# A change to a kernel

A Trainium2 kernel in raw Bass. Each change is traced through the code before it is run; then its result is given, and at the end why.

## The inputs

From the reference program:

~~~python
D_MODEL = 1024
BATCH = 1
SEQ = 256
DEPTH = 1
GRID_W = 64
CTX_LEN = 256
HEAD_DIM = 64
N_Q_HEADS = 8
N_KV_HEADS = 2
Q_PER_KV = N_Q_HEADS // N_KV_HEADS
ATTN_WIDTH = N_Q_HEADS * HEAD_DIM
KV_WIDTH = N_KV_HEADS * HEAD_DIM
WINDOW = 128
BLOCK = 128
ROPE_BASE = 10000.0
ROPE_PAIRS = HEAD_DIM // 4
CONV_WIDTH = D_MODEL // 2
CONV_K = 3
PEER_HEADS = 8
PEER_KEY_DIM = 256
PEER_N_KEYS = 128
PEER_N_EXPERTS = PEER_N_KEYS * PEER_N_KEYS
PEER_TOPK = 16
PEER_CHUNK = 128
N_MOD = 6
EPS = 1e-6
NEG_INF = -1e30
PROJ_SIZES = (ATTN_WIDTH, KV_WIDTH, KV_WIDTH, CONV_WIDTH, CONV_WIDTH, CONV_WIDTH, D_MODEL, D_MODEL)
PROJ_WIDTH = sum(PROJ_SIZES)
PROJ_SPLITS = tuple(int(s) for s in np.cumsum(PROJ_SIZES)[:-1])
KV_START = ATTN_WIDTH
KV_END = ATTN_WIDTH + 2 * KV_WIDTH
CHUNK = 64
N_META = 16
Q_BLOCK = 128
MLA_HEADS = 8
MLA_Q_RANK = 384
MLA_KV_RANK = 256
MLA_NOPE = 128
MLA_ROPE = 64
MLA_V = 128
ROPE_HALF = MLA_ROPE // 2
ROPE_THETA = 10000.0
GLA_HEADS = 4
GLA_DV = D_MODEL
def setup_inputs(seed=0):
    out = dict(first_inputs(seed))
    for name, value in second_inputs(seed + 1).items():
        if name != "x":
            out[name + "_2"] = value
    return out
def setup_inputs(seed=0):
    import zlib
    import numpy as np
    out = dict(_drawn_inputs(seed))
    spreads = {}
    factors = {'attn_sink': 5.771,
     'mla_q_norm_2': 8.0,
     'mla_kv_norm_2': 7.13,
     'qn_nope_2': 8.0,
     'qn_pe_2': 8.0,
     'kn_nope_2': 8.0,
     'kn_pe_2': 8.0,
     'gla_norm_2': 30.064,
     'gla_b_a_2': 3.889,
     'norm_ffn_2': 8.0}
    for name, (base, spread) in spreads.items():
        noise = np.random.default_rng([zlib.crc32(name.encode()), seed]).standard_normal(out[name].shape)
        drawn = base * np.exp(spread * noise) if base else spread * noise
        out[name] = jnp.asarray(drawn.astype(out[name].dtype))
    for name, factor in factors.items():
        out[name] = (out[name] * factor).astype(out[name].dtype)
    return out
~~~

## The kernel

This version passes the check below. Parts that the changes do not touch are left out, as marked.

~~~python
import math
import numpy as np
import concourse.bass as bass
from concourse import mybir
F32 = mybir.dt.float32
F32R = mybir.dt.float32r
U32 = mybir.dt.uint32
ALU = mybir.AluOpType
ACT = mybir.ActivationFunctionType
AX_X = mybir.AxisListType.X
P = 128
D = 1024
KD = D // P
T = 256
NT = T // P
CTX = 256
META = 16
TM = T + META
EPS = 1e-6
NEG = -1.0e30
HEAD = 64
GROUP = 4
WINDOW = 128
HEADS = 8
# ... lines 25 to 27 left out
LEVELS = 7
RING = 4
UNIT = KD * P
# ... lines 31 to 38 stand in the diff
MOD_ACC = 8
B_STAT = (3, 7)
B_SCORE = (4, 5)
B_PT = 6
# ... lines 43 to 63 left out
    at, n = {}, 0
# ... lines 65 to 80 left out
    ga, gv = w_in[:, 2304:3328], w_in[:, 3328:4352]
# ... lines 82 to 84 left out
    part = lambda i: w2[:, c[i]:c[i + 1]]
# ... lines 86 to 108 left out
    at, n = unit_table()
# ... lines 110 to 121 left out
    at, n = {}, 0
    for key, size in table:
        at[key] = (n, size)
# ... lines 125 to 142 left out
        first = i % (2 * half) < half
# ... lines 144 to 150 left out
        "iota": np.tile(np.arange(P), (P, 1)), "token": np.tile(i[:, None], (1, 64)),
# ... lines 152 to 154 left out
    place = np.where((i % HEAD < 32)[:, None], pos[None, :] // 64, pos[None, :] % 64).astype(f32)
# ... lines 156 to 160 left out
    first = {"rot": rotation(16), "cos": np.cos(angle), "sin": np.sin(angle),
             "mask": mask.transpose(1, 0, 2).reshape(P, -1)}
# ... lines 163 to 184 left out
        self.unit, self.ready, self.pairs, self.rows, self.cols = unit, ready, pairs, rows, cols
        self.engine, self.take = engine, take
        self.start, self.stop = True, True
        self.each = ()
def build(nc, stream, xc, metaT, vectors, common, consts1, consts2, keys1, keys2, w_a2, out):
    units, n_units = unit_table()
    top = [(nc.sbuf_base + 31) // 32 * 8]
    def place(name, shape, dtype=F32, at=None):
        size = math.prod(shape[1:])
        where = top[0] if at is None else at
        t = nc.alloc_sbuf_tensor_at(name, shape, dtype, offset=4 * where)
        if at is None:
            top[0] += (size + 7) // 8 * 8
        return t, where
    ring, _ = place("ring", [P, RING, UNIT])
    resid, _ = place("resid", [P, KD, T])
# ... lines 201 to 206 stand in the diff
    vec_at, n_vec = offsets(VECS)
    con_at, n_con = offsets(CONSTS)
    vec, _ = place("vec", [P, n_vec])
    con, _ = place("con", [P, n_con])
    mod, _ = place("mod", [P, 48, 2])
    scale1, _ = place("scale1", [P, KD, 2])
    scale2, _ = place("scale2", [P, KD])
    small, _ = place("small", [P, 32])
    half_gate, _ = place("half_gate", [P, KD])
# ... lines 216 to 223 stand in the diff
    def v_(name, i=0, n=1):
        a = vec_at[name][0] + i
        return vec[:, a:a + n]
# ... lines 227 to 229 left out
    ident, blk64, iota, ones = c_("ident"), c_("blk64"), c_("iota"), onesbuf[:, :]
# ... lines 231 to 233 left out
        def take(self, *shape):
            n = math.prod(shape)
            a = self.at
            self.at += n
            assert self.at <= self.n, (self.at, self.n)
            ap = self.t[:, a:a + n]
            if len(shape) == 2:
                ap = ap.rearrange("p (a b) -> p a b", a=shape[0])
            if len(shape) == 3:
                ap = ap.rearrange("p (a b c) -> p a b c", a=shape[0], b=shape[1])
            return ap
    gates_dram = {b: nc.dram_tensor(f"gates{b}", (P, P, P), F32, kind="Internal").ap() for b in (1, 2)}
    ps = nc.alloc_psum_tensor("ps", [P, 8, 512], F32)
    sems = {}
    def S(name):
        if name not in sems:
            sems[name] = nc.alloc_semaphore(name)
        return sems[name]
    def wait(eng, name, value):
        if value > 0:
            eng.wait_ge(S(name), value)
# ... lines 255 to 257 left out
    for unit in range(n_units):
# ... lines 259 to 263 left out
    def arrival(unit):
        return ring_full[place_of[unit]], 16 * nth_there[unit]
    def slot(unit):
        p = place_of[unit]
        return ring[:, p, :] if p < RING else s_area[:, (p - RING) * UNIT:(p - RING + 1) * UNIT]
# ... lines 269 to 286 left out
    G1.at = 3 * 2 * HALF
# ... lines 288 to 290 left out
    A2 = Space(arena, P * T)
# ... lines 292 to 297 left out
    hin, n2, sq2 = named("hin", KD, TM), A2.take(KD, TM), A2.take(KD, TM)
    cq_b, cqn, ckv_b, ckvn = named("cq", 3, T), A2.take(3, T), A2.take(2, TM), A2.take(2, TM)
    kpe_raw, kpe_n, kpe_rot = A2.take(TM), A2.take(TM), A2.take(TM)
    qnope, qnope_n = named("qnope", HEADS, T), named("qnope_n", HEADS, T)
    qpe, qpe_rot = named("qpe", 4, T), A2.take(4, T)
# ... lines 303 to 312 left out
    la, lb = G2.take(GLA_HEADS, TM), G2.take(GLA_HEADS, TM)
    silu_g = G2.take(KD, T)
    SA = Space(s_area, NT * HEADS * 2 * P)
# ... lines 316 to 321 stand in the diff
        out = []
        for shape in sizes:
# ... lines 324 to 345 left out
    acts = arena
    K = Space(gbuf, 10240)
# ... lines 348 to 351 left out
    gate_sum = K.take(2, 4)
    K.at = (K.at + 7) // 8 * 8
    picks_pos, _ = place("picks_pos", [P, 64], U32, at=gbuf_at + K.at)
# ... lines 355 to 370 stand in the diff
    def tile(group, unit, ready, pairs, rows, cols, engine, take):
        t = Tile(unit, ready, pairs, rows, cols, engine, take)
        if engine:
            taken[engine] += 1
        t.n, t.seq, t.bank = len(tiles), taken.get(engine, 0), len(tiles) % NPROJ
        tiles.append(t)
        group_of.setdefault(group, []).append(t.n)
    def std_pairs(unit, rhs, k=KD, at=0):
        return [(slot(unit)[:, at + i * P:at + (i + 1) * P], rhs[:, i]) for i in range(k)]
    def take_copy(dst):
        def f(kind, eng, src):
            return eng.copy(dst, src) if kind == "act" else eng.tensor_copy(dst, src)
        return f
    def take_func(dst, func):
        def f(kind, eng, src):
            return eng.activation(dst, src, func)
        return f
    def take_gate(dst):
        def f(kind, eng, src):
            return eng.activation(dst, src, ACT.Tanh, scale=0.5)
        return f
    def take_times(dst, other, scalar=None):
        def f(kind, eng, src):
            if scalar is None:
                return eng.tensor_tensor(dst, src, other, ALU.mult)
            return eng.scalar_tensor_tensor(dst, src, scalar, other, ALU.mult, ALU.mult)
        return f
    MOD_BANKS = (4, 5, 6, 7)
# ... lines 399 to 439 left out
    def v_pairs(u, src, t, n):
        return [(src[:, k, t:t + n], slot(u)[:, k * P:(k + 1) * P]) for k in range(KD)]
# ... lines 442 to 448 left out
        for _ in range((0, 2, 2, 1)[j]):
# ... lines 450 to 463 left out
        def f(kind, eng, src):
            chain(eng.tensor_tensor(z_b[:, i, :], src, gc_b[:, i, :], ALU.mult), eng)
            w = lambda tap: v_("conv_w", tap * 4 + i)
            chain(eng.tensor_scalar(conv_b[:, i, :], z_b[:, i, :], w(1), None, ALU.mult), eng)
            chain(eng.scalar_tensor_tensor(conv_b[:, i, 1:T], z_b[:, i, 0:T - 1], w(0), conv_b[:, i, 1:T],
                                           ALU.mult, ALU.add), eng)
            return eng.scalar_tensor_tensor(conv_b[:, i, 0:T - 1], z_b[:, i, 1:T], w(2), conv_b[:, i, 0:T - 1],
                                            ALU.mult, ALU.add)
# ... lines 472 to 496 left out
        def f(kind, eng, src):
            if n == 0:
                eng.wait_ge(S("taken_act"), sig1_taken)
            return eng.scalar_tensor_tensor(mixed[:, n, :], sga[:, n, :], 1.0, src, ALU.add, ALU.mult)
        return f
    def add_take(dst, gate, tmp):
        def f(kind, eng, src):
            chain(eng.scalar_tensor_tensor(tmp, gate, 1.0, src, ALU.add, ALU.mult), eng)
            return eng.tensor_tensor(dst, dst, tmp, ALU.add)
# ... lines 506 to 523 left out
        def f(kind, eng, src):
            dst = resid[:, n, :]
            if scalar is None:
                return eng.scalar_tensor_tensor(dst, src, 0.5, dst, ALU.mult, ALU.add)
            return eng.scalar_tensor_tensor(dst, src, scalar(n), dst, ALU.mult, ALU.add)
# ... lines 529 to 533 left out
    def group2(key, dst, ready, rhs, n, engine="act", k=KD, per=1, make=take_copy, width=None):
# ... lines 535 to 550 left out
    for i, u in enumerate(units["uq"]):
        for s in range(2):
            m = 2 * i + s
            dst = qnope[:, m, :] if m < HEADS else qpe[:, m - HEADS, :]
# ... lines 555 to 558 left out
    KT2 = [(0, P), (P, P), (T, META)]
    for half, u in enumerate(units["ukv_v"]):
        for t, (a, n) in enumerate(KT2):
# ... lines 562 to 571 stand in the diff
    gates2_taken = taken["act"]
    def wo_mla_take(n):
        def f(kind, eng, src):
            if n == 0:
                eng.wait_ge(S("taken_act"), gates2_taken)
            return eng.scalar_tensor_tensor(mixed2[:, n, :], sgate_a[:, n, :], 1.0, src, ALU.add, ALU.mult)
# ... lines 578 to 598 left out
    def pe_tiles(pe, numbers):
        for n in numbers:
            t = tiles[n]
            pe.wait_ge(S(arrival(t.unit)[0]), arrival(t.unit)[1])
            if t.ready:
                wait(pe, *t.ready)
            before = tiles[n - NPROJ] if n >= NPROJ else t
            if before.engine and n >= NPROJ:
                wait(pe, "taken_" + before.engine, before.seq)
            last = len(t.pairs) - 1
            for i, (lhs, rhs) in enumerate(t.pairs):
                for name in t.each:
                    wait(pe, name, i + 1)
                mm = pe.matmul(ps[0:t.rows, t.bank, 0:t.cols], lhs, rhs, start=(t.start and i == 0),
                               stop=(t.stop and i == last))
            mm.then_inc(S("tile_done"), 1)
    def take_tiles(kind, eng, numbers):
        for n in numbers:
            t = tiles[n]
            for m in weigh_at.get(n, ()):
                weigh_mod(kind, eng, m)
            if t.engine == kind:
                eng.wait_ge(S("tile_done"), n + 1)
                t.take(kind, eng, ps[0:t.rows, t.bank, 0:t.cols]).then_inc(S("taken_" + kind), 1)
# ... lines 623 to 632 stand in the diff
            self.each = each
            self.src = src
# ... lines 635 to 651 left out
        def act(self, eng):
            for r in self.ready:
                wait(eng, *r)
            for k in range(self.steps):
# ... lines 656 to 658 left out
                if self.each:
                    wait(eng, *self.each(k))
                eng.activation(self.squares[:, a, 0:self.cols], self.src[:, a, :], ACT.Square).then_inc(S("norm_squared"), 1)
            for g in range(len(self.groups)):
                eng.wait_ge(S("norm_inverted"), self.g0 + g + 1)
                r = self.root[:, (self.g0 + g) % 2, 0:self.cols]
# ... lines 665 to 670 stand in the diff
            for g, group in enumerate(self.groups):
                wait(eng, "norm_inverted", self.g0 + g - 1)
                bank = B_STAT[(self.g0 + g) % 2]
                for i, k in enumerate(group):
                    if self.each:
                        eng.wait_ge(S("norm_squared"), self.s0 + k + 1)
                    mm = eng.matmul(ps[:, bank, 0:self.cols], self.lhs, self.squares[:, k, 0:self.cols],
                                    start=(i == 0), stop=(i == len(group) - 1))
# ... lines 679 to 684 stand in the diff
                eng.wait_ge(S("norm_summed"), self.g0 + g + 1)
                chain(eng.tensor_scalar(r, ps[:, B_STAT[(self.g0 + g) % 2], 0:self.cols], 1.0 / self.width, EPS,
                                        ALU.mult, ALU.add), eng)
                eng.reciprocal(r, r).then_inc(S("norm_inverted"), 1)
            for r in self.ready:
                wait(eng, *r)
            n = len(self.groups)
            invert(0)
            for g in range(n):
# ... lines 694 to 700 left out
                for k in self.groups[g]:
                    ins = eng.scalar_tensor_tensor(self.dst(k), self.src[:, k, :], self.gain(k), root, ALU.mult, ALU.mult)
                    if self.done_each:
                        ins.then_inc(S(self.done_each), 1)
# ... lines 705 to 735 left out
    def early_hi(act, b, half, table="wq"):
        unit, h = units[f"{table}{b}"][0] + half // 2, halves(b, table) + half
# ... lines 738 to 742 left out
    def early_lo(dve, b, half, table="wq"):
        unit, h = units[f"{table}{b}"][0] + half // 2, halves(b, table) + half
# ... lines 745 to 748 left out
        def f(act, k):
            if k == KD - 2:
                early_hi(act, b, 0)
                early_hi(act, b, 1)
            if k == KD - 1:
                early_hi(act, b, 2)
# ... lines 755 to 757 left out
        def f(dve, root):
            for k in range(KD + ENTER_LAG):
                if k < KD:
                    dve.scalar_tensor_tensor(h_full[:, k, :], resid[:, k, :], gain(k), root, ALU.mult, ALU.mult)\
                       .then_inc(S("peer_in"), 1)
                j = k - ENTER_LAG
                if j < 0:
                    continue
                dve.wait_ge(S("hsplit_hi"), (b - 1) * KD + j + 1)
                hi, lo = hsplit[:, 0, j, :].bitcast(F32), hsplit[:, 1, j, :]
                if b == 1:
                    ins = dve.scalar_tensor_tensor(lo, h_full[:, j, :], mod[:, 24 + j, 0:1], hi, ALU.add, ALU.subtract)
                else:
                    ins = dve.tensor_tensor(lo, h_full[:, j, :], hi, ALU.subtract)
                ins.then_inc(S("hsplit_ready"), 1)
# ... lines 773 to 883 left out
    norm_ckv = Norm(ckv_b, sq2, 2, TM, [[0, 1]], ones, 256, rs2, [("norm_summed", 5)],
                    lambda k: v_("kv_norm", k), dst=lambda k: ckvn[:, k, :], done="ckv_ready")
    kpe3 = kpe_raw.rearrange("p (a t) -> p a t", a=1)
# ... lines 887 to 895 stand in the diff
                    [("o_gla_ready", 4), ("norm_summed", 27)], lambda k: v_("gla_norm", k % 2),
                    dst=lambda k: og_n[:, k, :], done="og_normed")
    ffn_taken = tiles[group_of["w_out"][-1]].seq
    norm_ffn = Norm(resid[:, :, :], sq2, KD, T, [list(range(KD))], ones, D, rs2, [],
                    None, apply=enter_peer(2, lambda k: v_("norm_ffn", k)), before_square=before_square(2),
                    each=lambda k: ("taken_dve", ffn_taken - KD + k + 1))
    rope_count = [0]
    class Rope:
        def __init__(self, items, n, rot, cos, sin, ready, tmp, done, taken=None):
# ... lines 905 to 957 left out
        def __init__(self, items, n_keys, key_tiles, scale, probs, pt, fill, ready, outs, step=None):
# ... lines 959 to 1085 left out
    for h in range(HEADS):
        outs2.append((region(h), attn2[:, h, :]))
        rows = slice((h % 2) * 64, (h % 2) * 64 + 64)
        for t in range(NT):
            q = slice(t * P, (t + 1) * P)
            items2.append(dict(
# ... lines 1092 to 1095 left out
                copy=h if t == NT - 1 else None, wait_out=h - 1))
    att2 = Attention(items2, TM, KT2, 192 ** -0.5, probs2, pt2,
                     pieces([group_of["gate_a"][4:], group_of["gate_b"]], len(items2)),
                     [("kn_ready", 1), ("rope2_ready", 2), ("taken_act", v2_taken)], outs2,
                     step=dict(pe=lambda eng, i: pe_gla_level(eng, i - 1), dve=lambda eng, i: dve_gla_level(eng, i),
                               act=lambda eng, i: act_gla_level(eng, i + 1)))
# ... lines 1102 to 1107 stand in the diff
                pe.wait_ge(S("gla_logit_taken"), 1)
            pe.matmul(ps[:, 4 + h % 3, 0:TM], wa2_b[0:16, h * P:(h + 1) * P], ga_b[0:16, :], start=True,
                      stop=True).then_inc(S("gla_logit"), 1)
    def dve_gla_decay(dve):
        dve.wait_ge(S("taken_act"), ga_taken)
# ... lines 1113 to 1135 left out
        act.activation(lb, lb, ACT.Exp, scale=-1.0).then_inc(S("gla_e"), 1)
        act.wait_ge(S("gla_e"), 1)
        act.activation(lb, lb, ACT.Ln, bias=1.0).then_inc(S("gla_log"), 1)
# ... lines 1139 to 1168 left out
        dist = t * LEVELS + n
# ... lines 1170 to 1183 left out
        src = ps[:, GLA_BANK, :].rearrange("p (h i) -> p h i", h=GLA_HEADS)
# ... lines 1185 to 1187 left out
        ins = dve.tensor_tensor(atmp, src, mask, ALU.mult)
# ... lines 1189 to 1191 left out
    def act_gla_level(act, m):
# ... lines 1193 to 1195 left out
        if n < LEVELS:
# ... lines 1197 to 1199 left out
            act.activation(gd, gd, ACT.Exp, scale=-1.0).then_inc(S("gla_fade"), 1)
    def pe_gla_level(pe, m):
# ... lines 1202 to 1204 left out
        wait(pe, "gla_kept", m)
# ... lines 1206 to 1208 left out
        mm.then_inc(S("gla_pair"), 1)
    def pe_gla_out(pe):
# ... lines 1211 to 1213 left out
        for h in range(GLA_HEADS):
            pe.transpose(ps[0:META, 3, h * P:(h + 1) * P], kdec[0][:, h, :], ident)
        for h in range(GLA_HEADS):
            mm = pe.transpose(ps[:, 6, h * P:(h + 1) * P], kdec[1][:, h, :], ident)
# ... lines 1218 to 1224 stand in the diff
            src = 2 if n == 0 else 0
            for h in range(GLA_HEADS):
                bank = 3 if h < 2 else 7
                mm = pe.matmul(ps[:, bank, (h % 2) * 256:(h % 2 + 1) * 256], kdecT[n][0:rows, h, :],
                               gv[0:rows, src, h * 256:(h + 1) * 256], start=True, stop=True)
            mm.then_inc(S("gla_state"), 1)
# ... lines 1231 to 1233 left out
        for t in range(NT):
            for h in range(GLA_HEADS):
                for e in range(2):
# ... lines 1237 to 1241 left out
                    if x % 4 == 3:
                        mm.then_inc(S("gla_o"), 1)
# ... lines 1244 to 1257 left out
    def act_gla_out(act):
        act.wait_ge(S("gla_turned"), 1)
        act.copy(kdecT[0][0:META, :, :], ps[0:META, 3, :].rearrange("p (h d) -> p h d", h=GLA_HEADS))
        act.copy(kdecT[1], ps[:, 6, :].rearrange("p (h d) -> p h d", h=GLA_HEADS)).then_inc(S("gla_turned_copied"), 1)
# ... lines 1262 to 1273 left out
        return pe.matmul(ps[:, bank, 0:T], w_lo, m_both[:, 0, :], start=False, stop=stop)
    UB = 4
# ... lines 1276 to 1282 stand in the diff
    TAKE_SLOT = 2 * TURN_UNIT + 4
    NQ = 16
    BEFORE = {"wq": 0, "u": NQ, "v": NQ + P}
    PER_BLOCK = NQ + 2 * P
    def halves(b, table):
        return ((b - 1) * PER_BLOCK + BEFORE[table]) * 2
    def banks_freed(b, table):
        return (b - 1) * (NQ + P + 4) + BEFORE[table]
    def peer_pe_scores(pe, b):
        pe.wait_ge(S("u_bank_free"), banks_freed(b, "u") + 4)
        pe.wait_ge(S(f"keys_loaded{b}"), 16)
        for t in range(NT):
            for j in range(16):
                bank = (4 if t == 0 else 0) + j // 4
                mm = pe.matmul(ps[:, bank, (j % 4) * P:(j % 4 + 1) * P],
                               q_area[:, j * T + t * P:j * T + (t + 1) * P], keys_area[:, j, :], start=True, stop=True)
                if j % 4 == 3:
                    mm.then_inc(S("peer_scored"), 1)
    def peer_act_scores(act, b):
        for m in range(8):
            t, n = m // 4, m % 4
# ... lines 1304 to 1310 stand in the diff
            eng.wait_ge(S("u_bank_free"), i * per + (banks_freed(b, table) + s + 1))
        if kind == "act":
            eng.wait_ge(S(arrival(unit)[0]), i * (16 * per // RING) + arrival(unit)[1])
        for half in range(2):
            hslot = (h0 + half) % HLRING
            raw = slot(unit)[:, half * HALF:(half + 1) * HALF]
            if kind == "pe":
                eng.wait_ge(S("split_hi"), i * 2 * per + (h0 + half + 1))
                eng.wait_ge(S("split_lo"), i * 2 * per + (h0 + half + 1))
                for n in range(KD // 2):
# ... lines 1321 to 1325 left out
                    mm = passes(eng, ps[:, s % 4, 0:T], w, m, k == 0, k == KD - 1)
                mm.then_inc(S("split_used"), 1)
            if kind == "act" and 2 * s + half >= ready:
                eng.wait_ge(S("split_used"), i * 2 * per + (h0 + half + HLRING * b - HLRING + 1))
                eng.copy(hl[:, hslot, 0, :], raw).then_inc(S("split_hi"), 1)
            if kind == "dve" and 2 * s + half >= ready:
                eng.wait_ge(S("split_hi"), i * 2 * per + (h0 + half + 1))
                eng.tensor_tensor(hl[:, hslot, 1, :], raw, hl[:, hslot, 0, :].bitcast(F32), ALU.subtract)\
# ... lines 1334 to 1340 stand in the diff
            for s in range(UB):
                u_unit(kind, eng, b, i, s, table=table)
    def load_gelu(act, b):
        act.activation(small[:, 15 + b:16 + b], v_("sink"), ACT.Gelu)
    def take_unit(eng, b, i, s, per=4, table="u"):
        eng.wait_ge(S("split_used"), i * 2 * per + (halves(b, table) + HLRING * b + 2 * s + 2))
        dst, func = (acts, ACT.Gelu) if table == "u" else (q_area, ACT.Copy)
        eng.activation(dst[:, ds(i * (per * T) + s * T, T)], ps[:, s % 4, 0:T], func).then_inc(S("u_bank_free"), 1)
    def topk_part(eng, i, q, n):
        t, h = i // 2, (i % 2) * ITEMS + q
        scores = s_area[:, t * 2048 + h * 256:t * 2048 + (h + 1) * 256]
        at = slice(q * TOPK, q * TOPK + 8)
# ... lines 1353 to 1375 left out
        if n == 6:
            eng.max(best[:, at], keybuf[:, :])
        if n == 7:
            eng.max_index(picks_pos[:, at], best[:, at], keybuf[:, :])
# ... lines 1380 to 1386 stand in the diff
    def lookup_part(eng, b, i, n):
        best = picks_best[:, i, :].rearrange("p (m k) -> p m k", k=TOPK)
        g4 = gates[:, i, :].rearrange("p (m k) -> p m k", k=TOPK)
        row = slice(i % 2 * 64, i % 2 * 64 + 64)
# ... lines 1391 to 1395 left out
        if n == 1:
            eng.tensor_scalar(rank1, pos_f, 1.0 / TOPK, -15.0 / 32, ALU.mult, ALU.add)
            eng.drain()
# ... lines 1399 to 1440 left out
        late = gates[:, 2:4, :].rearrange("p a b -> p (a b)")
# ... lines 1442 to 1444 left out
    def pool_scatter(pool, b):
# ... lines 1446 to 1448 left out
        for i in range(2):
            pool.wait_ge(S("picks_ready"), 2 * (b - 1) + i + 1)
            for head in range(ITEMS):
                wait(pool, "scattered", 16 * sent)
# ... lines 1453 to 1461 left out
    PER_ZERO = P * P // ZEROS // ZERO_PARTS
    def zero_part(eng, b, n):
# ... lines 1464 to 1520 stand in the diff
        at = s % GATE_RING
        dve.wait_ge(S(f"gates_in{at}"), i * 16 + 16 * ((b - 1) * N_IT + s // GATE_RING + 1))
        c = ds(i * (UB * T) + s * T, P)
        dve.tensor_tensor(acts[:, c], acts[:, c], gring[:, at, :], ALU.mult).then_inc(S("gate_applied"), 1)
    def v_loop(kind, eng, b):
        v_first = units[f"v{b}"][0]
        def last_banks(pe):
            for half in range(2):
                for s in (UB - 2, UB - 1):
                    h = halves(b, "v") + 2 * s + half
                    pe.wait_ge(S("split_hi"), (N_IT - 1) * 2 * UB + h + 1)
                    pe.wait_ge(S("split_lo"), (N_IT - 1) * 2 * UB + h + 1)
                for n in range(KD // 2):
                    for s in (UB - 2, UB - 1):
                        hslot = (halves(b, "v") + 2 * s + half) % HLRING
                        w = [hl[:, hslot, x, n * P:(n + 1) * P] for x in range(2)]
                        mm = wide_passes(pe, half * KD // 2 + n, w[0], w[1], csplit[:, s % CRING, :, :], False, s == UB - 1)
# ... lines 1538 to 1547 stand in the diff
                c = ds(i * (UB * T) + s * T, T)
                if kind == "act":
                    eng.wait_ge(S(arrival(unit)[0]), i * 16 + arrival(unit)[1])
                for half in range(2):
                    hslot = (h0 + half) % HLRING
                    part = slice(half * HALF, (half + 1) * HALF)
                    if kind == "act":
                        eng.wait_ge(S("split_used"), i * 2 * UB + (h0 + half + HLRING * b - HLRING + 1))
# ... lines 1556 to 1571 stand in the diff
                            w = [hl[:, hslot, x, n * P:(n + 1) * P] for x in range(2)]
                            mm = wide_passes(eng, half * KD // 2 + n, w[0], w[1], csplit[:, cslot, :, :],
                                             first and s == 0, False)
# ... lines 1575 to 1584 stand in the diff
        if kind == "pe":
            last_banks(eng)
    def peer_pe(pe, b):
        u_unit("pe", pe, b, 0, 0, first=True, table="wq")
        pe.wait_ge(S("peer_in"), KD * b)
        pe.drain().then_inc(S("split_used"), HLRING - EARLY)
# ... lines 1591 to 1597 left out
        u_loop("pe", pe, b, 1, TURN_UNIT // UB)
        for s in range(TURN_UNIT // UB * UB, P):
# ... lines 1600 to 1613 stand in the diff
        enter_act(act, b)
        for s in range(UB):
# ... lines 1616 to 1621 left out
        take_unit(act, b, NQ // UB, -1, table="wq")
        early_hi(act, b, 3, "u")
# ... lines 1624 to 1641 stand in the diff
            u_unit("dve", dve, b, 0, s, table="wq", ready=EARLY)
        u_loop("dve", dve, b, 1, NQ // UB, table="wq")
        for half in range(HLRING):
            early_lo(dve, b, half, "u")
        dve.wait_ge(S("peer_s_copied"), 8 * b)
        def between(n):
            i, step = divmod(n, ROUND_SLOTS)
            if i < ROUNDS and step < ITEMS * ITEM_SLOTS:
                topk_part(dve, i, *divmod(step, ITEM_SLOTS))
            elif i < ROUNDS:
# ... lines 1652 to 1666 stand in the diff
            src = ps[:, k, part * T:(part + 1) * T]
            if b == 1:
# ... lines 1669 to 1671 left out
        for k in range(KD + 1):
            half, n = divmod(k, KD // 2)
            if k < KD:
                if n < KD // 2 - 1:
                    dve.wait_ge(S("bank_final"), (b - 1) * (KD - 2) + half * (KD // 2 - 1) + n + 1)
                else:
                    dve.wait_ge(S("split_used"), used - 2 + 2 * half)
# ... lines 1679 to 1925 left out
~~~

## The check

Each version is built for the chip and then run in the instruction-level simulator with its race detector on. The run must end, and the outputs must be finite and agree with the reference within bounds. A version can fail by a data race, a semaphore race, a deadlock, NaN or inf, wrong values, a read of memory that it has not written, or a refusal by the build. The simulator fills memory that was never written with NaN and refuses most reads of bytes that still belong to an earlier tile.

## Change 1, to the kernel above

~~~diff
--- before.py
+++ after.py
@@ -31,8 +31,11 @@
 HALF = UNIT // 2
 HLRING = 4
 CRING = 4
-GRING = 4
-ACT_HOT = 4
+HOT_RING = 3
+PER_GROUP = 4
+N_GROUPS = P // PER_GROUP
+LATE = 12
+FIRST_LATE = P - LATE
 GATE_RING = 4
 ZEROS = 512
 NPROJ = 3
@@ -201,6 +204,9 @@
     s_area, _ = place("s_area", [P, NT * HEADS * 2 * P])
     arena, _ = place("arena", [P, P * T])
     gbuf, gbuf_at = place("gbuf", [P, 10240])
+    keybuf, _ = place("keybuf", [P, 2 * P])
+    tmpbuf, _ = place("tmpbuf", [P, 2 * P])
+    place("late_rest", [P, 4 * P])
     hl, _ = place("hl", [P, HLRING, 2, HALF], F32R, at=gbuf_at)
     hsplit, _ = place("hsplit", [P, 2, KD, T], F32R, at=gbuf_at + 2 * HLRING * HALF)
     csplit, _ = place("csplit", [P, CRING, 2, T], F32R, at=gbuf_at + 2 * HLRING * HALF + 2 * KD * T)
@@ -216,8 +222,6 @@
     twice_w, _ = place("twice_w", [P, 2, KD])
     onesbuf, _ = place("onesbuf", [P, P])
     topbuf, _ = place("topbuf", [P, 2, TOPK])
-    keybuf, _ = place("keybuf", [P, 2 * P])
-    tmpbuf, _ = place("tmpbuf", [P, 2 * P])
     gring, _ = place("gring", [P, GATE_RING, P])
     zeros, _ = place("zeros", [P, ZEROS])
     assert top[0] * 4 <= nc.sbuf_usable_end, (top[0] * 4, nc.sbuf_usable_end)
@@ -316,6 +320,7 @@
     sgate_a, sgate_b = SA.take(KD, T), SA.take(KD, T)
     gq, gk = A2.take(GLA_HEADS, T), A2.take(GLA_HEADS, TM)
     gv = A2.take(3, D)
+    gv_rows = A2.take(2, TM)
     assert hin.shape[1] * TM >= 4 * GLA_HEADS * P and P == T // 2
     def over(first, *sizes):
         at = arena_at(first)
@@ -355,16 +360,14 @@
     picks_key, _ = place("picks_key", [P, 2, 64], U32, at=gbuf_at + K.at + 64)
     picks_at, _ = place("picks_at", [P, 2, 64], U32, at=gbuf_at + K.at + 192)
     K.take(320)
+    late, _ = place("late", [P, LATE, P], at=gbuf_at + K.at)
+    assert K.at + LATE * P <= 10240 + 8 * P
     hit = s_area[:, 0:64 * TOPK].rearrange("p (c a) -> p c a", a=TOPK)
     KINDS = 5
-    sel = s_area[:, 1024:1024 + KINDS * P].rearrange("p (c t) -> p c t", c=KINDS)
-    hot1 = gbuf[:, 0:GRING * 8 * P].rearrange("p (r t i) -> p r t i", r=GRING, t=8)
-    hot2 = gbuf[:, GRING * 8 * P:2 * GRING * 8 * P].rearrange("p (r t i) -> p r t i", r=GRING, t=8)
     H = Space(s_area, NT * HEADS * 2 * P)
-    H.take(1664)
-    first_rows = [H.take(P) for _ in range(3)]
-    hot_dist = [H.take(ACT_HOT, P) for _ in range(2)]
-    first_rows += [H.take(P) for _ in range(5)]
+    hot1 = H.take(HOT_RING, PER_GROUP, P)
+    hot2 = H.take(HOT_RING, PER_GROUP, P)
+    sel = H.take(KINDS, P)
     tiles = []
     taken = {"act": 0, "dve": 0}
     group_of = {}
@@ -562,10 +565,16 @@
             pairs = [(ckvn[:, k, a:a + n], slot(u)[:, k * 512:(k + 1) * 512]) for k in range(2)]
             tile("ukv_v", u, None, pairs, n, 512, "act", take_copy(v2[0:n, t, half * 512:(half + 1) * 512]))
     v2_taken = taken["act"]
+    def gv_take(i):
+        def f(kind, eng, src):
+            wait(eng, "gv_turned", i - 1)
+            return eng.copy(gv_rows[:, i % 2, :], src)
+        return f
+    gv_tile, gv_seq = [], []
     for i, u in enumerate(units["gv"]):
-        for t, (a, n) in enumerate(KT2):
-            tile("gv", u, None, v_pairs(u, n2, a, n), n, P, "act", take_copy(gv[0:n, t, i * P:(i + 1) * P]))
-    gv_taken = taken["act"]
+        tile("gv", u, None, std_pairs(u, n2), P, TM, "act", gv_take(i))
+        gv_tile.append(len(tiles) - 1)
+        gv_seq.append(taken["act"])
     group2("gg", silu_g, None, nT, T, make=lambda d: take_func(d, ACT.Silu))
     group2("gate_a", sgate_a, None, nT, T, make=take_gate)
     group2("gate_b", sgate_b, None, nT, T, make=take_gate)
@@ -623,10 +632,40 @@
     def pieces(group, parts):
         n = group_of[group] if isinstance(group, str) else [m for g in group for m in g]
         return [n[len(n) * i // parts:len(n) * (i + 1) // parts] for i in range(parts)]
+    GV_GROUPS = ((0,), (1,), (), (2,), (3,), (), (4,), (5,), (), (6,), (7,), ())
+    GV_HALF = 4
+    def pe_gv_turn(pe, i):
+        pe.wait_ge(S("taken_act"), gv_seq[i])
+        if i == GV_HALF:
+            pe.wait_ge(S("gv_kept"), 1)
+        for t, (a, n) in enumerate(KT2):
+            mm = pe.transpose(ps[0:n, 4 + t, i % GV_HALF * P:(i % GV_HALF + 1) * P], gv_rows[:, i % 2, a:a + n], ident)
+        mm.then_inc(S("gv_turned"), 1)
+    def act_gv_keep(act, half):
+        act.wait_ge(S("gv_turned"), GV_HALF * (half + 1))
+        for t, (a, n) in enumerate(KT2):
+            ins = act.copy(gv[0:n, t, half * 512:(half + 1) * 512], ps[0:n, 4 + t, :])
+        ins.then_inc(S("gv_kept"), 1)
+    def gv_fill(kind, eng, g):
+        for i in GV_GROUPS[g]:
+            if kind == "pe":
+                pe_tiles(eng, gv_tile[i:i + 1])
+                if i:
+                    pe_gv_turn(eng, i - 1)
+            else:
+                take_tiles("act", eng, gv_tile[i:i + 1])
+                if i == GV_HALF:
+                    act_gv_keep(eng, 0)
+        if g == len(GV_GROUPS) - 1:
+            if kind == "pe":
+                pe_gv_turn(eng, len(gv_tile) - 1)
+            else:
+                act_gv_keep(eng, 1)
     norm_count = [0, 0, 0]
     class Norm:
         def __init__(self, src, squares, n, cols, groups, lhs, width, root, ready, gain, dst=None, done=None, apply=None, fill=None,
-                     each=None, done_each=None, before_square=None):
+                     each=None, done_each=None, before_square=None, beside=None):
+            self.beside = beside
             self.before_square = before_square
             self.fill = fill
             self.done_each = done_each
@@ -665,6 +704,8 @@
                 eng.sqrt(r, r).then_inc(S("norm_rooted"), 1)
                 if self.fill:
                     take_tiles("act", eng, self.fill[g])
+                if self.beside:
+                    self.beside("act", eng, g)
         def pe(self, eng):
             if not self.each:
                 eng.wait_ge(S("norm_squared"), self.s0 + 1)
@@ -679,6 +720,8 @@
                 mm.then_inc(S("norm_summed"), 1)
                 if self.fill:
                     pe_tiles(eng, self.fill[g])
+                if self.beside:
+                    self.beside("pe", eng, g)
         def dve(self, eng):
             def invert(g):
                 r = self.root[:, (self.g0 + g) % 2, 0:self.cols]
@@ -887,9 +930,9 @@
     norm_kpe = Norm(kpe3, sq2, 1, TM, [[0]], blk64, 64, rs2, [("norm_summed", 6)],
                     lambda k: v_("kn_pe"), dst=lambda k: kpe_n, done="kpe_ready")
     norm_qn = Norm(qnope, sq2, HEADS, T, flat_groups(HEADS), ones, P, rs2, [("taken_act", uq_taken), ("norm_summed", 7)],
-                   lambda k: v_("qn_nope"), dst=lambda k: qnope_n[:, k, :], done="qn_ready", fill=pieces("gv", 12)[:HEADS])
+                   lambda k: v_("qn_nope"), dst=lambda k: qnope_n[:, k, :], done="qn_ready", beside=gv_fill)
     norm_qpe = Norm(qpe, sq2, 4, T, flat_groups(4), blk64, 64, rs2, [("norm_summed", 15)],
-                    lambda k: v_("qn_pe"), dst=lambda k: qpe[:, k, :], done="qpe_ready", fill=pieces("gv", 12)[HEADS:])
+                    lambda k: v_("qn_pe"), dst=lambda k: qpe[:, k, :], done="qpe_ready", beside=lambda kind, eng, g: gv_fill(kind, eng, HEADS + g))
     norm_kn = Norm(knope, sq2, HEADS, TM, flat_groups(HEADS), ones, P, rs2, [("taken_act", uk_taken), ("norm_summed", 19)],
                    lambda k: v_("kn_nope"), dst=lambda k: knope_n[:, k, :], done="kn_ready", fill=pieces([group_of["gg"][4:], group_of["gate_a"][:4]], HEADS))
     norm_gla = Norm(o_gla, sq2, KD, T, [[2 * h, 2 * h + 1] for h in range(GLA_HEADS)], ones, 256, rs2,
@@ -1102,6 +1145,7 @@
     GLA_BANK = 3
     def pe_gla_decay(pe):
         pe.wait_ge(S("taken_act"), ga_taken)
+        pe.wait_ge(S("gv_kept"), 2)
         pe.wait_ge(S("wa2_loaded"), 16)
         for h in range(GLA_HEADS):
             if h == 3:
@@ -1218,7 +1262,7 @@
         mm.then_inc(S("gla_turned"), 1)
         pe_tiles(pe, group_of["wo_mla"][1:2])
         pe.wait_ge(S("gla_turned_copied"), 1)
-        pe.wait_ge(S("taken_act"), gv_taken)
+        pe.wait_ge(S("gv_kept"), 2)
         pe.wait_ge(S("norm_inverted"), 27)
         for n in range(2):
             rows = META if n == 0 else P
@@ -1276,7 +1320,7 @@
     N_IT = P // UB
     ITEMS = 4
     ROUNDS = NT * HEADS // ITEMS
-    ITEM_SLOTS, LOOK_SLOTS = 10, 18
+    ITEM_SLOTS, LOOK_SLOTS = 9, 18
     ROUND_SLOTS = ITEMS * ITEM_SLOTS + LOOK_SLOTS
     EXP_LAG = 2
     TURN_UNIT = ROUNDS * ROUND_SLOTS // 2 + 1
@@ -1304,7 +1348,7 @@
             act.wait_ge(S("peer_scored"), (b - 1) * 8 + m + 1)
             act.copy(s_area[:, t * 2048 + n * 512:t * 2048 + (n + 1) * 512],
                      ps[:, (4 if t == 0 else 0) + n, :]).then_inc(S("peer_s_copied"), 1)
-    def u_unit(kind, eng, b, i, s, per=4, extra=None, first=False, table="u", ready=0):
+    def u_unit(kind, eng, b, i, s, per=4, extra=None, first=False, table="u", ready=0, take=True):
         unit = units[f"{table}{b}"][0] + s
         h0 = halves(b, table) + 2 * s
         if kind == "pe":
@@ -1334,7 +1378,7 @@
                    .then_inc(S("split_lo"), 1)
             if kind == "dve" and extra:
                 extra(2 * s + half)
-        if kind == "act" and not (first and s < 2):
+        if kind == "act" and take and not (first and s < 2):
             take_unit(eng, b, i, s - 2, per, table)
     def u_loop(kind, eng, b, it0, it1, table="u"):
         with eng.Fori(it0, it1) as i:
@@ -1380,7 +1424,7 @@
             eng.match_replace(tmpbuf[:, :], best[:, at], keybuf[:, :], NEG)
         if n == 8:
             eng.max(best[:, at8], tmpbuf[:, :])
-        if n == 9:
+            eng.drain()
             eng.max_index(picks_pos[:, at8], best[:, at8], tmpbuf[:, :])
         eng.drain()
     ROUND = 1.5 * 2.0 ** 23
@@ -1464,57 +1508,70 @@
         rows = gates_dram[b].rearrange("j i t -> j (i t)")[:, n * PER_ZERO * ZEROS:(n + 1) * PER_ZERO * ZEROS]
         wide = zeros[:, :].rearrange("p (o n) -> p o n", o=1).broadcast_to([P, PER_ZERO, ZEROS])
         eng.dma_start(rows.rearrange("j (o n) -> j o n", o=PER_ZERO), wide).then_inc(S(f"zeroed{b}"), 16)
-    NG = P // 8
-    HOT_AHEAD = 2
+    FIRST_STEP = FIRST_LATE - 1
+    STEPS = LATE
+    def groups_of(step):
+        return [g for g in range(N_GROUPS) if g * STEPS // N_GROUPS == step]
+    def on_act(g):
+        return 1 + g % 2
     def base(b):
-        return (b - 1) * (NG + GRING)
-    def dve_hots(dve, b, g, slot_):
-        if g < 2:
-            dve.wait_ge(S("split_used"), halves(b, "u") + HLRING * b + 2 * P - 3 + g)
-        else:
-            dve.wait_ge(S("e_ready"), base(b) + g + 1)
-        c = slice(g * 8, g * 8 + 8)
-        dve.tensor_tensor(hot1[:, slot_, :, :], sel[:, 0, c].rearrange("p (t o) -> p t o", o=1).broadcast_to([P, 8, P]),
-                          iota.rearrange("p (o i) -> p o i", o=1).broadcast_to([P, 8, P]), ALU.is_equal)
-        if g == 1:
-            dve.wait_ge(S("e_ready"), base(b) + g + 1)
-        for t in range(ACT_HOT, 8):
-            ins = dve.tensor_scalar(hot2_row(g, t), iota, sel[:, 1, g * 8 + t:g * 8 + t + 1],
-                                    sel[:, 2, g * 8 + t:g * 8 + t + 1], ALU.is_equal, ALU.mult)
+        return (b - 1) * N_GROUPS
+    def hot_slot_free(eng, b, g):
+        if g >= HOT_RING:
+            eng.wait_ge(S("e_ready"), base(b) + g - HOT_RING + 1)
+    def dve_hots(dve, b, g):
+        hot_slot_free(dve, b, g)
+        at = g * PER_GROUP
+        c = slice(at, at + PER_GROUP)
+        dve.tensor_tensor(hot1[:, g % HOT_RING, :, :],
+                          sel[:, 0, c].rearrange("p (t o) -> p t o", o=1).broadcast_to([P, PER_GROUP, P]),
+                          iota.rearrange("p (o i) -> p o i", o=1).broadcast_to([P, PER_GROUP, P]), ALU.is_equal)
+        for t in range(on_act(g), PER_GROUP):
+            ins = dve.tensor_scalar(hot2[:, g % HOT_RING, t, :], iota, sel[:, 1, at + t:at + t + 1],
+                                    sel[:, 2, at + t:at + t + 1], ALU.is_equal, ALU.mult)
         ins.then_inc(S("hots_dve"), 1)
-    def hot2_row(g, t):
-        return first_rows[t] if g == 0 else hot2[:, g % GRING, t, :]
-    def act_hots(act, b, g, slot_):
+    def act_hots(act, b, g):
         if g == 0:
             act.wait_ge(S("sel_taken"), b)
-        dist = hot_dist[slot_ % 2]
-        one = lambda c, t: sel[:, c, g * 8 + t:g * 8 + t + 1]
-        for t in range(ACT_HOT):
-            ins = act.activation(dist[:, t, :], iota, ACT.Abs, bias=one(3, t))
+        hot_slot_free(act, b, g)
+        one = lambda c, t: sel[:, c, g * PER_GROUP + t:g * PER_GROUP + t + 1]
+        row = lambda t: hot2[:, g % HOT_RING, t, :]
+        for t in range(on_act(g)):
+            ins = act.activation(row(t), iota, ACT.Abs, bias=one(3, t))
         ins.then_inc(S("hot_dist_ready"), 1)
-        act.wait_ge(S("hot_dist_ready"), g + ((b - 1) * NG + 1))
-        if g > 0:
-            act.wait_ge(S("e_ready"), base(b) + g + 1)
-        for t in range(ACT_HOT):
-            ins = act.activation(hot2_row(g, t), dist[:, t, :], ACT.Relu, bias=one(2, t), scale=one(4, t))
+        act.wait_ge(S("hot_dist_ready"), base(b) + g + 1)
+        for t in range(on_act(g)):
+            ins = act.activation(row(t), row(t), ACT.Relu, bias=one(2, t), scale=one(4, t))
         ins.then_inc(S("hots_act"), 1)
-    def e_banks(slot_):
-        return ps[:, 2 * slot_:2 * slot_ + 2, :].rearrange("p s n -> p (s n)")
-    def pe_gates(pe, b, g, slot_):
-        pe.wait_ge(S("hots_dve"), g + ((b - 1) * NG + 1))
-        pe.wait_ge(S("hots_act"), g + ((b - 1) * NG + 1))
-        pe.wait_ge(S("gated"), g + (base(b) + 1))
-        for t in range(8):
-            mm = pe.matmul(e_banks(slot_)[:, t * P:(t + 1) * P], hot1[:, slot_, t, :], hot2_row(g, t),
+    def e_bank(g):
+        return ps[:, 4 + g % 4, :].rearrange("p (t i) -> p i t", t=PER_GROUP)
+    def pe_gates(pe, b, g):
+        pe.wait_ge(S("hots_dve"), base(b) + g + 1)
+        pe.wait_ge(S("hots_act"), base(b) + g + 1)
+        if g >= 4:
+            pe.wait_ge(S("late_kept"), base(b) + g - 3)
+        for t in range(PER_GROUP):
+            mm = pe.matmul(ps[:, 4 + g % 4, t * P:(t + 1) * P], hot1[:, g % HOT_RING, t, :], hot2[:, g % HOT_RING, t, :],
                            start=True, stop=True)
         mm.then_inc(S("e_ready"), 1)
-    def dve_multiply(dve, b, g, slot_):
+    def acts_of(g):
+        return acts[:, :].rearrange("p (i t) -> p i t", t=T)[:, :, P + g * PER_GROUP:P + (g + 1) * PER_GROUP]
+    def dve_multiply(dve, b, g):
         if g == 0:
-            dve.wait_ge(S("u_bank_free"), banks_freed(b + 1, "wq"))
-        dve.wait_ge(S("e_ready"), g + (base(b) + GRING + 1))
-        a8 = acts[:, :].rearrange("p (i t) -> p i t", t=T)[:, :, ds(g * 8 + P, 8)]
-        src = e_banks(slot_).rearrange("p (t i) -> p i t", t=8)
-        dve.tensor_tensor(a8, a8, src, ALU.mult).then_inc(S("gated"), 1)
+            dve.wait_ge(S("u_bank_free"), banks_freed(b, "u") + FIRST_LATE + 4)
+        dve.wait_ge(S("e_ready"), base(b) + g + 1)
+        a4 = acts_of(g)[:, 0:FIRST_LATE, :]
+        dve.tensor_tensor(a4, a4, e_bank(g)[:, 0:FIRST_LATE, :], ALU.mult).then_inc(S("gated"), 1)
+    def act_keep_late(act, b, g):
+        act.wait_ge(S("gated"), base(b) + g + 1)
+        if g == 0 and b > 1:
+            act.wait_ge(S("late_used"), b - 1)
+        act.copy(late[:, :, g * PER_GROUP:(g + 1) * PER_GROUP], e_bank(g)[:, FIRST_LATE:P, :]).then_inc(S("late_kept"), 1)
+    def dve_multiply_late(dve, b):
+        dve.wait_ge(S("late_kept"), base(b + 1))
+        dve.wait_ge(S("u_bank_free"), banks_freed(b + 1, "wq"))
+        a = acts[:, FIRST_LATE * T:].rearrange("p (i t) -> p i t", t=T)[:, :, P:T]
+        dve.tensor_tensor(a, a, late[:, :, :], ALU.mult).then_inc(S("late_used"), 1)
     def ds(a, n):
         return bass.ds(a, n) if not isinstance(a, int) else slice(a, a + n)
     def multiply(dve, b, i, s):
@@ -1538,10 +1595,24 @@
                     if n < KD // 2 - 1:
                         mm.then_inc(S("bank_final"), 1)
                 mm.then_inc(S("split_used"), 2)
+        def first_weights():
+            for half in range(2):
+                h = halves(b, "v") + half
+                part = slice(half * HALF, (half + 1) * HALF)
+                if kind == "act":
+                    if half == 0:
+                        eng.wait_ge(S(arrival(v_first)[0]), arrival(v_first)[1])
+                    eng.wait_ge(S("split_used"), h + HLRING * b - HLRING + 1)
+                    eng.copy(hl[:, h % HLRING, 0, :], slot(v_first)[:, part]).then_inc(S("split_hi"), 1)
+                if kind == "dve":
+                    eng.wait_ge(S("split_hi"), h + 1)
+                    eng.tensor_tensor(hl[:, h % HLRING, 1, :], slot(v_first)[:, part], hl[:, h % HLRING, 0, :].bitcast(F32),
+                                      ALU.subtract).then_inc(S("split_lo"), 1)
         def body(i, first, last):
             for s in range(UB):
                 if kind == "pe" and last and s >= UB - 2:
                     continue
+                split_ahead = first and s == 0
                 unit = v_first + s
                 cslot = s % CRING
                 h0 = halves(b, "v") + 2 * s
@@ -1556,16 +1627,22 @@
                         if half == 0:
                             eng.wait_ge(S("gate_applied"), i * UB + ((b - 1) * P + s + 1))
                             eng.copy(csplit[:, cslot, 0, :], acts[:, c]).then_inc(S("csplit_hi"), 1)
-                        eng.copy(hl[:, hslot, 0, :], slot(unit)[:, part]).then_inc(S("split_hi"), 1)
+                        if not split_ahead:
+                            eng.copy(hl[:, hslot, 0, :], slot(unit)[:, part]).then_inc(S("split_hi"), 1)
                     if kind == "dve":
                         if half == 0:
                             eng.wait_ge(S("csplit_hi"), i * UB + ((b - 1) * P + s + 1))
-                            eng.tensor_tensor(csplit[:, cslot, 1, :], acts[:, c], csplit[:, cslot, 0, :].bitcast(F32),
-                                              ALU.subtract)
-                        eng.wait_ge(S("split_hi"), i * 2 * UB + (h0 + half + 1))
-                        eng.tensor_tensor(hl[:, hslot, 1, :], slot(unit)[:, part], hl[:, hslot, 0, :].bitcast(F32),
-                                          ALU.subtract).then_inc(S("split_lo"), 1)
+                            ins = eng.tensor_tensor(csplit[:, cslot, 1, :], acts[:, c],
+                                                    csplit[:, cslot, 0, :].bitcast(F32), ALU.subtract)
+                            if split_ahead:
+                                ins.then_inc(S("csplit_first"), 1)
+                        if not split_ahead:
+                            eng.wait_ge(S("split_hi"), i * 2 * UB + (h0 + half + 1))
+                            eng.tensor_tensor(hl[:, hslot, 1, :], slot(unit)[:, part], hl[:, hslot, 0, :].bitcast(F32),
+                                              ALU.subtract).then_inc(S("split_lo"), 1)
                     if kind == "pe":
+                        if split_ahead and half == 0:
+                            eng.wait_ge(S("csplit_first"), b)
                         eng.wait_ge(S("split_hi"), i * 2 * UB + (h0 + half + 1))
                         eng.wait_ge(S("split_lo"), i * 2 * UB + (h0 + half + 1))
                         for n in range(KD // 2):
@@ -1575,10 +1652,17 @@
                         mm.then_inc(S("split_used"), 1)
                 if kind == "dve" and not (last and s >= UB - 2):
                     multiply(eng, b, i, s + 2)
+        first_weights()
+        if kind == "act":
+            take_unit(eng, b, N_IT, -1)
         if kind == "dve":
+            for g in groups_of(STEPS - 1):
+                dve_multiply(eng, b, g)
             for s in range(2):
                 multiply(eng, b, 0, s)
         body(0, True, False)
+        if kind == "dve":
+            dve_multiply_late(eng, b)
         with eng.Fori(1, N_IT - 1) as i:
             body(i, False, False)
         body(N_IT - 1, False, True)
@@ -1600,14 +1684,11 @@
             u_unit("pe", pe, b, 0, s)
             if s == TURN_UNIT:
                 pe_turn(pe, b)
-        pe.drain().then_inc(S("e_ready"), GRING)
-        pe.drain().then_inc(S("gated"), GRING)
-        pe.wait_ge(S("u_bank_free"), banks_freed(b, "u") + P + 2)
-        pe_gates(pe, b, 0, 0)
+            if s >= FIRST_STEP:
+                for g in groups_of(s - FIRST_STEP):
+                    pe_gates(pe, b, g)
         pe.wait_ge(S("u_bank_free"), banks_freed(b + 1, "wq"))
-        for g in range(1, NG):
-            pe_gates(pe, b, g, g % GRING)
-        pe.wait_ge(S("gated"), b * (NG + GRING))
+        pe.wait_ge(S("late_kept"), base(b + 1))
         v_loop("pe", pe, b)
     def peer_act(act, b):
         act.drain().then_inc(S("u_bank_free"), 4)
@@ -1624,18 +1705,31 @@
         peer_act_scores(act, b)
         load_gelu(act, b)
         exp_at = {(i * ROUND_SLOTS + ITEMS * ITEM_SLOTS) // 2 + EXP_LAG: i for i in range(ROUNDS)}
-        for s in range(P):
+        for s in range(FIRST_STEP):
             u_unit("act", act, b, 0, s, first=True, ready=HLRING)
             if s in exp_at:
                 i = exp_at[s]
                 act.wait_ge(S("gates_shifted"), ROUNDS * (b - 1) + i + 1)
                 act.activation(gates[:, i, :], gates[:, i, :], ACT.Exp).then_inc(S("gates_exp"), 1)
-        act_hots(act, b, 0, 0)
-        take_unit(act, b, N_IT, -2)
-        take_unit(act, b, N_IT, -1)
-        for g in range(1, NG):
-            act_hots(act, b, g, g % GRING)
-        act.wait_ge(S("gated"), b * (NG + GRING))
+        first = groups_of(0)
+        act_hots(act, b, first[0])
+        u_unit("act", act, b, 0, FIRST_STEP)
+        for g in first[1:]:
+            act_hots(act, b, g)
+        take_unit(act, b, 0, FIRST_STEP - 1)
+        for step in range(STEPS):
+            s = FIRST_STEP + step
+            u_unit("act", act, b, 0, s + 1, take=False)
+            if step:
+                now = groups_of(step)
+                act_hots(act, b, now[0])
+                for g in groups_of(step - 1):
+                    act_keep_late(act, b, g)
+                for g in now[1:]:
+                    act_hots(act, b, g)
+            take_unit(act, b, 0, s)
+        for g in groups_of(STEPS - 1):
+            act_keep_late(act, b, g)
         v_loop("act", act, b)
     def peer_dve(dve, b):
         for s in range(UB):
@@ -1652,15 +1746,20 @@
                 lookup_part(dve, b, i, step - ITEMS * ITEM_SLOTS)
             if n == TAKE_SLOT:
                 take_turned(dve, b)
-        for s in range(P):
+        for s in range(FIRST_STEP):
             u_unit("dve", dve, b, 0, s, extra=between, ready=HLRING)
-        for g in range(HOT_AHEAD):
-            dve_hots(dve, b, g, g)
-        for g in range(NG):
-            if g + HOT_AHEAD < NG:
-                dve_hots(dve, b, g + HOT_AHEAD, (g + HOT_AHEAD) % GRING)
-            dve_multiply(dve, b, g, g % GRING)
-        dve.wait_ge(S("gated"), b * (NG + GRING))
+        first = groups_of(0)
+        for g in first[:-1]:
+            dve_hots(dve, b, g)
+        u_unit("dve", dve, b, 0, FIRST_STEP)
+        dve_hots(dve, b, first[-1])
+        for step in range(STEPS):
+            if step:
+                for g in groups_of(step - 1):
+                    dve_multiply(dve, b, g)
+                for g in groups_of(step):
+                    dve_hots(dve, b, g)
+            u_unit("dve", dve, b, 0, FIRST_STEP + step + 1)
         v_loop("dve", dve, b)
         used = halves(b + 1, "wq") + HLRING * b
         def add_half(k, part):
~~~

### Trace

**1. Hunks in order.**
- Constants: GRING and ACT_HOT go. HOT_RING 3, PER_GROUP 4, N_GROUPS 32, LATE 12 and FIRST_LATE 116 arrive.
- keybuf and tmpbuf move to directly behind gbuf, followed by late_rest (512 words).
- gv_rows is taken from A2.
- `late` is placed at gbuf_at + K.at. hot1, hot2 and sel are re-laid in s_area.
- gv tiles become 8 transposed tiles of 272 columns, with gv_take and a gv_turned wait.
- gv_fill, pe_gv_turn and act_gv_keep use banks 4 to 6 with gv_turned and gv_kept. Norm gains `beside`.
- pe_gla_decay and pe_gla_out wait on gv_kept 2.
- ITEM_SLOTS is 9, and the old slots 8 and 9 are fused with a drain. u_unit gains `take`.
- Gate functions are rewritten: banks 4 to 7, semaphores e_ready, gated, late_kept, late_used.
- v_loop gains first_weights, csplit_first, a last take_unit, the last dve_multiply calls and dve_multiply_late.
- peer_pe, peer_act and peer_dve interleave the groups with units 115 to 127.

**2. gv path.** GV_GROUPS has 12 entries for 8 + 4 norm groups. PE at i=1 fills tile 1, then turns tile 0. ACT writes gv_rows slot i%2 after `gv_turned >= i-1`. For i=2 that is 1, so tile 0 has been turned and its slot is free. PE turns tile 1 only after tile 2's matmul, and that matmul does not need ACT's copy of tile 2. For half 0, ACT at i=4 takes tile 4 (needs gv_turned 3, reached at PE's i=3) and then waits for 4. PE issues tile 4 and turns tile 3, giving 4. Turn 4 waits for gv_kept 1, which follows. The last group turns tile 7, and ACT waits for 8. No cycle here. Norm sums use banks 3 and 7, projection tiles banks 0 to 2 and the turns 4 to 6, so the banks are disjoint.

**3. Fused topk slot.** `eng.max(best[:, at8])`, `eng.drain()`, then max_index: the added drain separates the read from the write. Rounds take 4 × (36 + 18) = 216 slots at two a unit, hence units 0 to 107. take_turned sits at slot 2·109+4 = 222, unit 111. Both precede unit 115, so DVE has left keybuf, tmpbuf and the turn before the gate groups begin.

**4. Group schedule.** groups_of(step) is g·12//32 == step. Step 0 holds 0, 1, 2; step 1 holds 3, 4, 5; step 2 holds 6, 7; step 10 holds 27, 28, 29; step 11 holds 30, 31. PE runs pe_gates for step k after unit 115+k, so step 11 follows unit 126, and unit 127 has an empty group list.

**5. First trips.** DVE: hots 0 and 1, unit 115, hots 2, unit 116, then multiply 0, 1, 2. ACT: hots 0, unit 115 with take 113, hots 1 and 2, take 114, split 116, take 115. dve_multiply(0) waits for `banks_freed(b, "u") + 116 + 4`, which is the four initial increments plus takes 0 to 115; take 115 is issued in ACT's step 0, before anything that waits for gated. At step 1 ACT splits 117, builds hots 3 (e_ready ≥ 1, from PE's group 0), then keeps 0 to 2 after gated 1 to 3. DVE provides those before its hots 3. PE group 4 waits for late_kept 1. This closes.

**6. Middle trip, step 2.** ACT splits 118, builds hots 6 (e_ready ≥ 4), keeps 3 to 5, builds hots 7, takes 117. DVE multiplies 3, 4, 5, builds hots 6 and 7, then does unit 118, whose split_hi ACT has already issued. Splitting ahead of the keeps is what holds the cycle open.

**7. Last trip.** Step 11 on ACT: split unit 127, hots 30, keep 27 to 29, hots 31, take 126. After the loop:
`for g in groups_of(STEPS - 1): act_keep_late(act, b, g)`, then `v_loop("act", act, b)`.
act_keep_late(30) begins with `act.wait_ge(S("gated"), base(b) + g + 1)`, which for b=1 is gated ≥ 31.

Step 11 on DVE: multiply 27 to 29, hots 30 and 31, unit 127. gated is now 30. The next call is `v_loop("dve", dve, b)`, which first runs `first_weights()` and only afterwards `for g in groups_of(STEPS - 1): dve_multiply(eng, b, g)`.

**8. Does DVE's first_weights need ACT's?** It begins with `eng.wait_ge(S("split_hi"), h + 1)`, where h = halves(b, "v"). For b=1, h = (16+128)·2 = 288, so the wait is for 289. ACT raises split_hi once per half: 32 for wq and 256 for u (the early halves replace skipped ones, by the same numbering u_unit uses), 288 in all through unit 127. Increment 289 is ACT's copy of v half 0, which stands in ACT's own first_weights, inside v_loop and after the keeps. The printed early_hi calls that name another table use "u", not "v".

**9. Could gated reach 31 elsewhere?** The old `pe.drain().then_inc(S("gated"), GRING)` is removed, and the printed increment is dve_multiply's. Groups 30 and 31 are multiplied only inside v_loop. DVE executes its queue in order, so the multiply cannot pass the split_hi wait. ACT is likewise strict FIFO by the Trainium skill's "PSUM — Partial Sum Buffer", so its v copy cannot pass the gated wait. The result is a cycle: ACT keep(30) → DVE multiply(30) → DVE split_hi 289 → ACT v half 0 → ACT keep(30). PE waits for late_kept 32 and cannot help.

**10. Remaining place: late against csplit.** csplit occupies words 8192 to 10240 of gbuf, and slot 3 starts at 9728. The build assertion needs K.at ≤ 9728. The topk data must lie above hl and hsplit, which are live beside it, so K.at is above 8192. `late` therefore covers word 9728. DVE's body(0) writes csplit slot 3 before dve_multiply_late reads `late`. That would overwrite the kept gates of some late units, but it is reached only after step 9's cycle. The exact K.at is in lines left out.

**11. Weighing.** The cycle uses fixed program order and exact counts, so it arises on every schedule in the first peer layer, before any v work. The overlap of step 10 comes later. The forecast is a deadlock.

Verdict before the run: it deadlocks (chance of passing: 3 in 100).

### Result

The version deadlocked.

~~~text
DeadlockException: Deadlock detected!
simulate(): machine quiescent with 19 timeline(s) still parked — deadlock:
  core 0 I-1197: parked on SemWait { wait: SyncWait { sync_type: semaphore, id: 119, ant_name: Some("zeroed2"), wait_mode: sem_ge_imm, wait_value: Some(256), wait_reg: None }, receive_overhead_ns: 8 }
  core 0 I-12412: parked on SemWait { wait: SyncWait { sync_type: semaphore, id: 151, ant_name: Some("u_bank_free"), wait_mode: sem_ge_imm, wait_value: Some(148), wait_reg: None }, receive_overhead_ns: 12 }
  core 0 I-15768: parked on SemWait { wait: SyncWait { sync_type: semaphore, id: 112, ant_name: Some("split_lo"), wait_mode: sem_ge_reg, wait_value: None, wait_reg: Some("SP_tmp_367") }, receive_overhead_ns: 0 }
  core 0 I-3380: parked on SemWait { wait: SyncWait { sync_type: semaphore, id: 162, ant_name: Some("gated"), wait_mode: sem_ge_imm, wait_value: Some(31), wait_reg: None }, receive_overhead_ns: 8 }
  core 0 I-7367: parked on SemWait { wait: SyncWait { sync_type: semaphore, id: 149, ant_name: Some("split_hi"), wait_mode: sem_ge_imm, wait_value: Some(289), wait_reg: None }, receive_overhead_ns: 7 }
[cut]
~~~

## Trying a fix

Steps 7 to 9 found it: ACT's keep of group 30 is parked on `gated` 31, DVE's `first_weights` on `split_hi` 289. The last multiplies must precede `first_weights`. Step 10's overlap follows, so `dve_multiply_late` must precede the gates that admit `csplit` writes.

~~~diff
--- before.py
+++ after.py
@@ -1653,15 +1653,15 @@
                 if kind == "dve" and not (last and s >= UB - 2):
                     multiply(eng, b, i, s + 2)
+        if kind == "dve":
+            for g in groups_of(STEPS - 1):
+                dve_multiply(eng, b, g)
         first_weights()
         if kind == "act":
             take_unit(eng, b, N_IT, -1)
         if kind == "dve":
-            for g in groups_of(STEPS - 1):
-                dve_multiply(eng, b, g)
+            dve_multiply_late(eng, b)
             for s in range(2):
                 multiply(eng, b, 0, s)
         body(0, True, False)
-        if kind == "dve":
-            dve_multiply_late(eng, b)
         with eng.Fori(1, N_IT - 1) as i:
             body(i, False, False)
~~~

Groups 30 and 31 need only hots already issued and `late_kept` 28, so `gated` reaches 32 and ACT goes on to `split_hi` 289. ACT's take of unit 127 needs nothing later from DVE, so the late multiply can wait for 148. Every `csplit` write then follows the read of `late` through `gate_applied`. The main risk is a hidden fault in left-out lines, such as a live buffer under `late`. Chance of passing: 80 in 100.

The patched version passed the check.

The run confirms that the patch cures the cycle; the patched version was not run on a chip. "The last multiplies must precede `first_weights`" is too strong: ACT's keeps of groups 30 and 31 could instead follow ACT's own `first_weights`. The patch gives up DVE's first weight split before those multiplies and the late multiply behind `body(0, True, False)`. That second move guesses at the left-out `K.at`, and no run tested it alone.

## Why change 1 failed

The deciding rule is the code's wait order together with strict FIFO queues, which the Trainium skill's "PSUM — Partial Sum Buffer" gives for ScalarE and VectorE: an instruction behind an unmet wait cannot supply what another engine needs to clear that wait. In the original kernel all `dve_multiply` calls preceded `v_loop` on DVE, so the cycle did not exist. A chip would hang too (not run).

The trace in hindsight. The forecast was right, by the real cause. Steps 7 to 9 decided it.

Step 9 has one false point: "PE waits for late_kept 32". PE meets `pe.wait_ge(S("u_bank_free"), banks_freed(b + 1, "wq"))` first. That asks for 148, while the initial 4, the 16 takes of wq and takes 0 to 126 give 147. The wait on 148 in the message is very likely this one. The cycle is unaffected.

Step 6's last sentence is false too. DVE multiplies groups 3 to 5 before it waits for the split of unit 118, and PE computes them before unit 118, so ACT's keeps of those groups do not depend on that split. Splitting ahead is not needed to prevent a cycle there; DVE's multiplies standing before its unit 118 already prevent it.

Step 10 rested on K.at, whose lines are left out. The failing run never reached its overlap of `late` with csplit slot 3 at word 9728. The patched version reads `late` before any csplit write of the v loop, so its pass does not show whether the overlap would have given wrong values.

To carry over. When a software-pipelined tail is split between code before and inside a shared loop function, write out each engine's waits and increments across that call boundary, and check that no engine waits before the call for work that its partner does only after a wait inside it for that engine's own later work.
